# A change to a kernel

A Trainium2 kernel in Tile. Each change is traced through the code before it is run; then its result is given, and at the end why.

## The inputs

From the reference program:

~~~python
D_MODEL = 1024
BATCH = 1
SEQ = 512
DEPTH = 2
GRID_W = 64
CTX_LEN = 256
N_MIXERS = 2
GLA_HEADS = 4
GLA_DK = D_MODEL // 2
GLA_DV = D_MODEL
GLA_DK_HEAD = GLA_DK // GLA_HEADS
GLA_DV_HEAD = GLA_DV // GLA_HEADS
GLA_LOW_RANK = 16
GLA_GATE_NORM = 16.0
GLA_CHUNK = 64
ROPE_BASE = 10000.0
NA_HEADS = 16
NA_HEAD_DIM = D_MODEL // NA_HEADS
NA_KH = 8
NA_KW = 16
D_FF = 2816
CONV_W = 3
EPS = 1e-6
BLOCK = 128
MLA_HEADS = 8
MLA_NOPE = 64
MLA_ROPE = 32
MLA_V = 64
MLA_Q_RANK = 384
MLA_KV_RANK = 256
SB_HEADS = 8
SB_DIM = 64
RET_HEADS = 8
RET_DK = 64
RET_DV = 64
BRANCH_WIDTH = 512
N_BRANCH = 3
D_FF_2 = 4 * D_MODEL
IN_SIZES = (MLA_Q_RANK, MLA_KV_RANK, MLA_ROPE,
            SB_HEADS * SB_DIM, SB_HEADS * SB_DIM, SB_HEADS * SB_DIM,
            RET_HEADS * RET_DK, RET_HEADS * RET_DK, RET_HEADS * RET_DV, RET_HEADS * RET_DV,
            N_BRANCH * D_MODEL)
D_IN = sum(IN_SIZES)
_drawn_inputs = setup_inputs
def setup_inputs(seed=0):
    out = dict(first_inputs(seed))
    for name, value in second_inputs(seed + 1).items():
        if name != "x":
            out[name + "_2"] = value
    return out
def setup_inputs(seed=0):
    import zlib
    import numpy as np
    out = dict(_drawn_inputs(seed))
    spreads = {}
    factors = {'norm1_g': 4.853,
     'norm2_g': 4.669,
     'ffn_conv_b': 7.171,
     'gla_a_b': 4.37,
     'gla_norm_g': 8.0,
     'na_rpb': 8.0,
     'norm_mix_g_2': 2.799,
     'mla_q_norm_g_2': 8.0,
     'mla_kv_norm_g_2': 8.0,
     'ret_norm_g_2': 6.805,
     'final_norm_g_2': 8.12,
     'norm_mlp_g_2': 5.118}
    for name, (base, spread) in spreads.items():
        noise = np.random.default_rng([zlib.crc32(name.encode()), seed]).standard_normal(out[name].shape)
        drawn = base * np.exp(spread * noise) if base else spread * noise
        out[name] = __import__('jax').numpy.asarray(drawn.astype(out[name].dtype))
    for name, factor in factors.items():
        out[name] = (out[name] * factor).astype(out[name].dtype)
    return out
~~~

## The kernel

This version passes the check below. Parts that the changes do not touch are left out, as marked.

~~~python
from contextlib import ExitStack
import numpy as np
import concourse.bass as bass
import concourse.tile as tile
from concourse import mybir
F32 = mybir.dt.float32
F32R = mybir.dt.float32r
U32 = mybir.dt.uint32
I32 = mybir.dt.int32
AF = mybir.ActivationFunctionType
ALU = mybir.AluOpType
AX = mybir.AxisListType
PSUM = bass.MemoryType.PSUM
P = 128
NL = 512
NC = 256
NT = NL + NC
KD = 8
EPS = 1e-6
NEG = -1.0e30
VEC = {}
# ... lines 22 to 37 left out
        ("ident", P), ("ones", P), ("invr", 1), ("invm", 1), ("sgr", 1), ("sgm", 1), ("pio2", 1),
        ("uf", P), ("ub", P), ("ident2", P),
        ("mask_sb", P), ("blk64", P), ("tri_sb", P), ("neg_sb", P), ("neg_mla", P), ("nones", P),
    ):
        CON[name] = (off, n)
        off += n
    return off
NCON = _con_layout()
NCON0 = CON["uf"][0]
SEGS = (8, 7, 7)
T2 = 16
# ... lines 49 to 54 stand in the diff
GF = (0.95, 1.2)
LEVELS = (64, 32, 16, 8, 4, 2, 1)
def _constants():
    i = np.arange(P)
    row, col = i[:, None], i[None, :]
    c = np.zeros((P, NCON), np.float32)
    def put(name, a):
        o, n = CON[name]
        c[:, o:o + n] = a
    put("ident", np.eye(P))
# ... lines 65 to 89 left out
    sg = np.where((i // 32) % 2 == 0, -1.0, 1.0)[:, None]
    rope = np.stack([np.cos(ang.astype(np.float64)), sg * np.sin(ang.astype(np.float64))], 1)
# ... lines 92 to 122 left out
def _lay_out(inp):
# ... lines 124 to 126 left out
    out["cT"] = np.ascontiguousarray(g["ctx"][0].reshape(NC, KD, P).transpose(2, 1, 0))
    c2 = np.stack([g["c"][0], g["c_ctx"]], 0)
    out["c2"] = np.ascontiguousarray(c2.reshape(2, KD, P).transpose(2, 1, 0)).reshape(P, 16)
    aw, ab = [], []
    for l in range(2):
        w = g["ada_w"][l].reshape(KD, P, 6, KD, 4, 32)
        b = g["ada_b"][l].reshape(6, KD, P)
        for va, vb in ((1, 0), (2, 3), (4, 5)):
# ... lines 135 to 138 left out
            else:
                aw.append(s.transpose(0, 1, 4, 2, 3, 5).reshape(KD, P, 2048))
            ab.append(np.concatenate([b[va], b[vb]], 0).T)
    out["ada_w"] = np.ascontiguousarray(np.stack(aw, 0))
# ... lines 143 to 166 left out
    out["gla_wo"] = _wt(g["gla_w_out"][0], 8, P)
    for l in range(2):
        out[f"ffn_in{l}"] = _wt(g["ffn_w_in"][l], 8, P)
        wo = g["ffn_w_out"][l]
        c0 = 0
        for s, n in enumerate(SEGS):
            out[f"ffn_out{l}{s}"] = _wt(wo[c0 * P:(c0 + n) * P], n, P)
# ... lines 174 to 176 left out
    out["na_wo"] = _wt(g["na_w_out"][0], 8, P)
# ... lines 178 to 199 left out
def weave(main, filler, scale=1.0):
    debt = 0.0
    for w in main:
        debt += w * scale
        while debt > 0:
            c = next(filler, None)
            if c is None:
                debt = 0.0
                break
            debt -= c
def mixed(main, side, every):
    t = 0.0
    for w in main:
        yield w
        t += w
        if t >= every:
            t -= every
            c = next(side, None)
            if c is not None:
                yield c
def drain(gen):
    for _ in gen:
        pass
class Net:
    def __init__(self, tc, io):
# ... lines 225 to 231 stand in the diff
        return self.ps.tile([P, 1024], F32, tag="s2", bufs=2, name="s2")
    def mm(self):
        return self.ps.tile([P, 512], F32, tag="mm", bufs=self.nmm, name="mm")
    def con(self, name):
        o, n = CON[name]
        if o >= NCON0:
            b, t = self.cst2
            return t[:, o - b:o - b + n]
        return self.cst[:, o:o + n]
    def load_con(self, pool, first, last, queue=None):
# ... lines 242 to 245 left out
    def vec(self, name, j, n=1):
        o, _ = VEC[name]
# ... lines 248 to 252 left out
    def exp_ln(self, after=None):
# ... lines 254 to 262 left out
    def prefetch(self, *srcs):
        self.ready = [self.weight(s, s.shape[-1]) for s in srcs]
    def weight(self, src, n):
        nc = self.nc
        if self.ready:
            return self.ready.pop(0)
        st = self.W.tile([P, 1024], F32, tag="wst", bufs=2, name="wst")
        nc.sync.dma_start(out=st[:, :n], in_=src)
        hi = self.W.tile([P, 1024], F32R, tag="whi", bufs=3, name="whi")
        lo = self.W.tile([P, 1024], F32R, tag="wlo", bufs=3, name="wlo")
        nc.scalar.activation(out=hi[:, :n], in_=st[:, :n], func=AF.Copy)
        nc.vector.tensor_tensor(out=lo[:, :n], in0=st[:, :n], in1=hi[:, :n].bitcast(F32), op=ALU.subtract)
        return hi, lo
    def split(self, hi, lo, src):
        self.nc.scalar.activation(out=hi, in_=src, func=AF.Copy)
        self.nc.vector.tensor_tensor(out=lo, in0=src, in1=hi.bitcast(F32), op=ALU.subtract)
    def mm3(self, outs, whi, wlo, xs, first, last):
        nc = self.nc
        for o, (xh, xl) in zip(outs, xs):
            nc.tensor.matmul(o, whi, xh, start=first, stop=False)
        for o, (xh, xl) in zip(outs, xs):
            nc.tensor.matmul(o, whi, xl, start=False, stop=False)
        for o, (xh, xl) in zip(outs, xs):
            nc.tensor.matmul(o, wlo, xh, start=False, stop=last)
    def setup(self, ctx):
        tc, nc, io = self.tc, self.nc, self.io
        ent = ctx.enter_context
        self.C = ent(tc.tile_pool(name="const", bufs=1))
        self.W = ent(tc.tile_pool(name="wts", bufs=1))
# ... lines 292 to 295 left out
    def rstd(self, out, acc, n, feats, ps=None):
        nc = self.nc
        for o in range(0, n, 512):
            e = min(n, o + 512)
            z = self.mm()[:, :e - o] if ps is None else ps[:, o:e]
# ... lines 301 to 303 left out
    def gada(self, sg, pool, tags, lag=0):
        nc, io = self.nc, self.io
        ps = self.ps.tile([P, 512], F32, tag="ad", bufs=1, name="ad")
        steps = [(kc, half) for kc in range(KD) for half in range(2)]
        st = []
        for i in range(len(steps) + lag):
            if i < len(steps):
                kc, half = steps[i]
                t = self.sb(pool, [P, 1024], *tags[i % len(tags)])
                nc.sync.dma_start(out=t, in_=io["ada_w"][sg - 1, kc, :, half * 1024:(half + 1) * 1024])
                st.append(t)
            if i >= lag:
                kc, half = steps[i - lag]
                for gg in range(2):
                    g = 2 * half + gg
                    nc.tensor.matmul(ps[32 * g:32 * g + 32, :], self.scT[:, kc, :],
# ... lines 320 to 323 left out
        nc.vector.transpose(out=t[:, :512], in_=ps)
        m = self.C.tile([P, 16, 2], F32, name=f"mod{sg}")
        b = self.vec("ada_b", 16 * sg, 16).unsqueeze(2).to_broadcast([P, 16, 2])
        nc.vector.tensor_tensor(out=m, in0=t[:, :512].rearrange("p (j r) -> p j r", r=32)[:, :, 0:2], in1=b, op=ALU.add)
        self.mod[sg] = m
    def ada0(self, pool, tags):
        nc, io = self.nc, self.io
        ps = self.ps.tile([P, 512], F32, tag="ad", bufs=1, name="ad")
# ... lines 332 to 340 left out
        m = self.mod[0] = self.C.tile([P, 16, 2], F32, name="mod0")
        gs = self.C.tile([P, 8, 2], F32, name="gs0")
        yield gs
        for q in range(4):
            for kc in range(KD):
                for g in range(4):
                    o = (kc % 2) * 512 + g * P
                    nc.tensor.matmul(ps[32 * g:32 * g + 32, q * P:q * P + P], self.scT[:, kc, :],
                                     st[4 * q + kc // 2][:, o:o + P], start=(kc == 0), stop=(kc == KD - 1),
                                     skip_group_check=True)
            t = self.sb(pool, [P, NT], "gl", 2)[:, :P]
            nc.vector.transpose(out=t, in_=ps[:, q * P:q * P + P])
# ... lines 353 to 357 left out
            nc.vector.scalar_tensor_tensor(out=gs[:, J], in0=m[:, J], scalar=1.0,
# ... lines 359 to 363 left out
    def gains(self, sg, half, gname, l):
        nc = self.nc
        gs = self.C.tile([P, 8, 2], F32, name=f"gs{sg}")
        g = self.vec(gname, 8 * l, 8).unsqueeze(2).to_broadcast([P, 8, 2])
        nc.vector.scalar_tensor_tensor(out=gs, in0=self.mod[sg][:, 8 * half:8 * half + 8, :], scalar=1.0, in1=g,
                                       op0=ALU.add, op1=ALU.mult)
        return gs
    def sumsq(self, pool, x, k, parts, tags):
        nc = self.nc
        lo, hi = min(p[0] for p in parts), max(p[1] for p in parts)
        acc = self.sb(pool, [P, hi], *tags["acc"])
        for j in range(k):
            sq = self.sb(pool, [P, hi], *tags["sq"]) if j else acc
            for p in parts:
# ... lines 378 to 381 left out
    def token_rstd(self, pool, x, parts, tags, ps=None):
        lo, hi = min(p[0] for p in parts), max(p[1] for p in parts)
        self.exp_ln()
        acc = self.sumsq(pool, x, KD, parts, tags)
        rs = self.sb(tags.get("keep", pool), [P, hi], *tags["rs"])
        self.rstd(rs[:, lo:hi], acc[:, lo:hi], hi - lo, 1024, ps)
        return rs
    def modulate(self, pool, x, gs, sh, shoff, hh, hl, parts, tags, perm=False, rs=None):
        nc = self.nc
        hi = max(p[1] for p in parts)
        if rs is None:
            rs = self.token_rstd(pool, x, parts, tags)
        for j in range(KD):
            t = self.sb(pool, [P, hi], *tags["sq"])
            for a, b, r in parts:
                nc.vector.scalar_tensor_tensor(out=t[:, a:b], in0=x[:, j, a:b], scalar=gs[:, j, r:r + 1], in1=rs[:, a:b],
                                               op0=ALU.mult, op1=ALU.mult)
            for a, b, r in parts:
                bias = sh[:, shoff + j, r:r + 1]
                u, h, l = t[:, a:b], hh[:, j, a:b], hl[:, j, a:b]
                if perm and a == NC:
                    u = u.rearrange("p (r b c) -> p b r c", r=8, b=4)
                    h, l = (z.rearrange("p (b r c) -> p b r c", b=4, r=8) for z in (h, l))
                    nc.scalar.activation(out=h, in_=u, func=AF.Identity, bias=bias)
                    nc.scalar.activation(out=t[:, a:b], in_=t[:, a:b], func=AF.Identity, bias=bias)
                    nc.vector.tensor_tensor(out=l, in0=u, in1=h.bitcast(F32), op=ALU.subtract)
                else:
                    nc.scalar.activation(out=h, in_=u, func=AF.Identity, bias=bias)
                    nc.vector.scalar_tensor_tensor(out=l, in0=u, scalar=bias, in1=h.bitcast(F32), op0=ALU.add,
                                                   op1=ALU.subtract)
    def modulate0(self, pool, x, gs, sh, shoff, hh, hl, parts, tag, js):
        nc = self.nc
        for j in js:
            u = self.sb(pool, [P, NT], *tag)
            for a, b, r in parts:
                sc, bi = gs[:, j, r:r + 1], sh[:, shoff + j, r:r + 1]
                nc.scalar.activation(out=hh[:, j, a:b], in_=x[:, j, a:b], func=AF.Identity, scale=sc, bias=bi)
                nc.gpsimd.tensor_scalar(out=u[:, a:b], in0=x[:, j, a:b], scalar1=sc, scalar2=bi, op0=ALU.mult,
                                        op1=ALU.add)
            lo, hi = min(p[0] for p in parts), max(p[1] for p in parts)
            nc.vector.tensor_tensor(out=hl[:, j, lo:hi], in0=u[:, lo:hi], in1=hh[:, j, lo:hi].bitcast(F32),
                                    op=ALU.subtract)
    def start(self, x):
        nc, io = self.nc, self.io
        c2 = self.C.tile([P, KD, 2], F32, name="c2")
        nc.sync.dma_start(out=c2, in_=io["c2"].rearrange("p (k r) -> p k r", r=2))
        nc.gpsimd.dma_start(out=self.cst, in_=io["con"][:, :NCON0])
        nc.gpsimd.dma_start(out=self.vecs, in_=io["vecs"])
        for j in range(0, KD, 2):
            nc.sync.dma_start(out=x.t[j // 2][:, :, NC:NT], in_=io["xT"][:, j:j + 2, :])
            nc.scalar.dma_start(out=x.t[j // 2][:, :, 0:NC], in_=io["cT"][:, j:j + 2, :])
        self.scT = self.C.tile([P, KD, 32], F32, name="scT")
# ... lines 434 to 439 stand in the diff
        next(ada0)
        w3 = [self.weight(io["gla_a1"][0, 0], 512), self.weight(io["gla_qkr"][0, 0], 1024)]
        gs0 = next(ada0)
        w3.append(self.weight(io["gla_qkr"][4, 0], 1024))
        xs = [[(hh[:, k, NC:NT], hl[:, k, NC:NT]), (hh[:, k, 0:NC], hl[:, k, 0:NC])] for k in range(KD)]
        u = pool.tile([64, NT], F32, name="u")
        nc.vector.memset(u, 1.0)
        accs = [(self.mm(), self.mm())] + [(t[:, :512], t[:, 512:]) for t in (self.s2(), self.s2())]
        def first(js):
            for k in js:
                for i, ((pl, pc), (whi, wlo)) in enumerate(zip(accs, w3)):
                    m = P if i else 64
                    self.mm3([pl[:m, :], pc[:m, :NC]], whi[:, m * k:m * k + m], wlo[:, m * k:m * k + m], xs[k],
                             k == 0, k == KD - 1)
        for q in range(5):
            if q < 4:
                next(ada0)
                for j in range(2 * q, 2 * q + 2):
                    nc.vector.tensor_tensor(out=x[:, j, :], in0=x[:, j, :], in1=rs, op=ALU.mult)
                self.modulate0(pool, x, gs0, self.mod[0], 8, hh, hl, [(0, NC, 1), (NC, NT, 0)], ("E", 3),
# ... lines 460 to 470 left out
        for d in range(2):
            nc.scalar.activation(out=u[32 * d:32 * d + 16, NC:NT], in_=pl[32 * d:32 * d + 16, :], func=AF.Copy)
            nc.scalar.activation(out=u[32 * d:32 * d + 16, 0:NC], in_=pc[32 * d:32 * d + 16, :NC], func=AF.Copy)
        self.tap("u", u)
        def proj(piece):
            whi, wlo = self.weight(io["gla_qkr"][piece, 0], 1024)
            pl, pc = self.mm(), self.mm()
            for k in range(KD):
                self.mm3([pl, pc[:, :NC]], whi[:, P * k:P * k + P], wlo[:, P * k:P * k + P], xs[k], k == 0, k == KD - 1)
                if k < KD - 1:
                    yield 0.98
            return pl, pc
# ... lines 483 to 485 left out
        def qk_proj(h):
            qk = QK[h] = self.sb(pool, [P, 2, NT], "qk", 2)
            raw = self.sb(pool, [P, 2, NL], "rw", 2)
            for i, sc in ((0, P ** -0.5), (1, 1.0)):
                pl, pc = accs[1 + i] if h == 0 else (yield from proj(h + 4 * i))
                nc.scalar.activation(out=raw[:, i, :], in_=pl, func=AF.Copy, scale=sc)
                nc.scalar.activation(out=qk[:, i, 0:NC], in_=pc[:, :NC], func=AF.Copy, scale=sc)
                yield 0.98
            sw = self.sb(pool, [P, 2, NL], "rw", 2)
            for b in range(4):
                s = b ^ 1
                nc.scalar.dma_start(out=sw[32 * b:32 * b + 32], in_=raw[32 * s:32 * s + 32])
            cs = rope[:, 0:1, :].to_broadcast([P, 2, NL])
            sn = rope[:, 1:2, :].to_broadcast([P, 2, NL])
            nc.vector.tensor_tensor(out=qk[:, :, NC:NT], in0=raw, in1=cs, op=ALU.mult)
            nc.gpsimd.tensor_tensor(out=sw, in0=sw, in1=sn, op=ALU.mult)
            nc.vector.tensor_tensor(out=qk[:, :, NC:NT], in0=qk[:, :, NC:NT], in1=sw, op=ALU.add)
            self.tap(f"qk{h}", qk)
        def v_proj(h):
            v = V[h] = self.sb(pool, [P, 6, 256], "v", 1)
            w2 = [self.weight(io["gla_v"][h, i], 1024) for i in range(2)]
            for n2 in range(3):
                pv = self.mm()
                for m in range(2):
                    n = 2 * n2 + m
                    for k in range(KD):
                        whi, wlo = w2[k // 4]
                        ws = slice(256 * (k % 4), 256 * (k % 4) + 256)
                        o = pv[:, 256 * m:256 * m + 256]
                        xh, xl = hh[:, k, n * P:n * P + P], hl[:, k, n * P:n * P + P]
                        nc.tensor.matmul(o, xh, whi[:, ws], start=(k == 0), stop=False)
                        nc.tensor.matmul(o, xh, wlo[:, ws], start=False, stop=False)
                        nc.tensor.matmul(o, xl, whi[:, ws], start=False, stop=(k == KD - 1))
# ... lines 519 to 525 left out
        def r_proj(h):
            sr = SR[h] = self.sb(pool, [P, 2, NT], "sr", 1)
            for i in range(2):
                pl, pc = yield from proj(8 + 2 * h + i)
                self.act(out=sr[:, i, NC:NT], in_=pl, func=AF.Silu)
                self.act(out=sr[:, i, 0:NC], in_=pc[:, :NC], func=AF.Silu)
                yield 0.98
            self.exp_ln()
        def gates(h, B):
            bc = B["bc"] = self.sb(pool, [P, 2, NT], "bc", 1)
            ls = []
            for d in range(2):
                z = self.s2()
# ... lines 539 to 541 left out
                l = self.sb(pool, [P, NT], "gl", 2)
# ... lines 543 to 556 left out
        def level_e(ln, bc, qk):
# ... lines 558 to 560 left out
            def half(t, s):
# ... lines 562 to 568 left out
            nc.vector.tensor_tensor(out=half(E[:, 1, :], 0), in0=bm, in1=half(b, 0), op=ALU.subtract)
            nc.vector.tensor_tensor(out=half(E[:, 1, :], 1), in0=cm, in1=half(c, 1), op=ALU.subtract)
# ... lines 571 to 573 left out
        def decays(d, B, qk):
            f = self.sb(pool, [P, 2, NT], "F", 2)
            bd = B["bc"][:, d, :]
# ... lines 577 to 584 left out
            B["F", d], B["dec", d] = f, dec
        def intra(h, B):
            yield from gates(h, B)
            qk, bc = QK[h], B["bc"]
            A = B["A"] = self.sb(pool, [P, 6, P], "A", 1)
            ap_ = self.s2()
# ... lines 591 to 593 left out
            nc.vector.tensor_tensor(out=A, in0=chunks(ap_[:, :NT]),
# ... lines 595 to 597 left out
            for ln in range(len(LEVELS)):
                if ln + 1 < len(LEVELS):
                    Es.append(level_e(ln + 1, bc, qk))
                if ln in (3, 5):
                    decays((ln - 3) // 2, B, qk)
                E = Es[ln]
                lp = self.s2()
# ... lines 605 to 607 left out
                nc.vector.copy_predicated(A, lev[:, ln:ln + 1, :].bitcast(U32).to_broadcast([P, 6, P]),
                                          chunks(lp[:, :NT]))
                yield 3.0
            self.tap(f"A{h}", A)
        def inter(h, B):
            qk, A, v, sr = QK[h], B["A"], V[h], SR[h]
            S, kts = [], []
            for d in range(2):
                tp = self.s2()
                for n in range(6):
                    nc.tensor.transpose(tp[:, n * P:n * P + P], B["F", d][:, 1, n * P:n * P + P], self.con("ident"))
                kt = self.sb(pool, [P, NT], "gl", 2)
                nc.scalar.activation(out=kt, in_=tp[:, :NT], func=AF.Copy)
                kts.append(kt)
                yield 1.0
            for d in range(2):
                order = (0, 1, 2, 3, 4, 5) if d == 0 else (1, 0, 5, 4, 3, 2)
                states = {order[0]: None}
                for i, n in enumerate(order[:5]):
                    if i % 4 == 0:
                        dp = self.s2()
# ... lines 629 to 633 left out
                    else:
                        nc.vector.scalar_tensor_tensor(out=s, in0=states[n], scalar=B["dec", d][:, n:n + 1], in1=o,
# ... lines 636 to 639 left out
            y = B["y"] = self.sb(pool, [P, 2, NT], "y", 1)
            for n0, cnt in ((0, 4), (4, 2)):
                op = self.s2()
                w = cnt * P
                t0 = n0 * P
                for dv in range(2):
                    for m in range(cnt):
                        n = n0 + m
                        o = op[:, 512 * dv + m * P:512 * dv + m * P + P]
                        terms = [(v[:, n, P * dv:P * dv + P], A[:, n, :])]
                        for d in range(2):
                            if S[d][n] is not None:
                                terms.append((S[d][n][:, P * dv:P * dv + P], B["F", d][:, 0, n * P:n * P + P]))
# ... lines 653 to 655 left out
                yh = y[:, :, t0:t0 + w]
                ov = op.rearrange("p (e t) -> p e t", e=2)[:, :, :w]
                nc.vector.tensor_copy(yh, ov)
                sq = self.sb(pool, [P, 2, NT], "E", 3)
                nc.scalar.activation(out=sq[:, :, :w], in_=yh, func=AF.Square)
                nc.vector.tensor_tensor(out=sq[:, 0, :w], in0=sq[:, 0, :w], in1=sq[:, 1, :w], op=ALU.add)
                yield 3.0
                rs = self.sb(pool, [P, NT], "gl", 2)
                self.rstd(rs, sq[:, 0, :w], w, 256, self.s2())
                nc.vector.tensor_tensor(out=yh, in0=yh, in1=rs[:, :w].unsqueeze(1).to_broadcast([P, 2, w]), op=ALU.mult)
                for dv in range(2):
                    nc.vector.scalar_tensor_tensor(out=yh[:, dv, :], in0=yh[:, dv, :], scalar=self.vec("gla_norm_g", dv),
                                                   in1=sr[:, dv, t0:t0 + w], op0=ALU.mult, op1=ALU.mult)
        def ada():
            for sg in range(1, 6):
                yield from self.gada(sg, pool, (("aw", AW),), AW - 1)
# ... lines 672 to 677 stand in the diff
            B = {}
# ... lines 679 to 707 stand in the diff
                    pv = o.rearrange("p (b r c) -> p r b c", b=4, r=8)
                    xv, xo = (t.rearrange("p (r b c) -> p r b c", r=8, b=4) for t in (x[:, n, a:b], perm[:, n, :]))
                    for b4 in range(4):
                        nc.vector.scalar_tensor_tensor(out=xo[:, :, b4], in0=pv[:, :, b4], scalar=gsc, in1=xv[:, :, b4],
                                                       op0=ALU.mult, op1=ALU.add)
# ... lines 713 to 718 stand in the diff
        mod = self.mod[sg]
        def proj(piece):
            outs = [self.mm() for _ in parts]
            whi, wlo = self.weight(io[f"ffn_in{l}"][piece, 0], 1024)
            for k in range(KD):
                self.mm3([o[:, :b - a] for o, (a, b, r) in zip(outs, parts)], whi[:, P * k:P * k + P],
                         wlo[:, P * k:P * k + P], [(hh[:, k, a:b], hl[:, k, a:b]) for a, b, r in parts],
                         k == 0, k == KD - 1)
            return outs
        c0 = 0
        for s, cnt in enumerate(SEGS):
            hid = []
            for n in range(c0, c0 + cnt):
                cv = self.sb(pool, [P, hi], *tcv)
                w0, w1, w2 = (self.vec("conv_w", 66 * l + 22 * i + n) for i in range(3))
                for o, (a, b, r) in zip(proj(n), parts):
# ... lines 735 to 741 left out
                for o, (a, b, r) in zip(proj(22 + n), parts):
                    nc.vector.tensor_tensor(out=cv[:, a:b], in0=o[:, :b - a], in1=cv[:, a:b], op=ALU.mult)
                yh = self.sb(pool, [P, hi], *tyh, F32R)
                yl = self.sb(pool, [P, hi], *tyl, F32R)
                self.split(yh[:, lo:hi], yl[:, lo:hi], cv[:, lo:hi])
                hid.append((yh, yl))
            c0 += cnt
            self.block1_out(f"ffn_out{l}{s}", cnt, lambda k: hid[k][0], lambda k: hid[k][1], x, sg, 1, parts)
    def na(self, hh, hl, yh, yl, pool):
        nc, io = self.nc, self.io
        msk = pool.tile([P, 7, P], F32, name="namask")
        nc.scalar.dma_start(out=msk, in_=io["namask"].rearrange("p (n q) -> p n q", q=P))
        LAT, CTX = slice(NC, NT), slice(0, NC)
        KR = ((0, 2), (0, 3), (1, 4), (2, 4))
        BO = (0, 2, 2, 5)
        lat = [(hh[:, j, LAT], hl[:, j, LAT]) for j in range(KD)]
        ctx = [(hh[:, j, CTX], hl[:, j, CTX]) for j in range(KD)]
        qs, ks, vs, live = {}, {}, {}, {}
        def proj(p):
            q = qs[p] = [self.sb(pool, [P, NL], "q", 4, F32R) for _ in range(2)]
            k = ks[p] = [self.sb(pool, [P, NT], "k", 4, F32R) for _ in range(2)] + [self.sb(pool, [P, NT], "kl", 2, F32R)]
            half = (slice(0, 64), slice(64, 128))
            def keys(o, cols):
                for e, R in enumerate(half):
                    nc.scalar.activation(out=k[e][R, cols], in_=o[R], func=AF.Copy)
                for e, R in enumerate(half):
                    nc.vector.tensor_tensor(out=k[2][R, cols], in0=o[R], in1=k[e][R, cols].bitcast(F32), op=ALU.subtract)
            o = yield from self.gproj(io["na_qk"][p, 0], lat, KD)
            for e, R in enumerate(half):
                nc.scalar.activation(out=q[e][R], in_=o[R], func=AF.Copy, scale=0.125)
            for e, R in enumerate(half):
                nc.vector.scalar_tensor_tensor(out=q[e][half[1 - e]], in0=o[R], scalar=0.125, in1=q[e][R].bitcast(F32),
                                               op0=ALU.mult, op1=ALU.subtract)
            yield 0.65
            w = self.weight(io["na_qk"][8 + p, 0], 1024)
            o = yield from self.gproj(None, lat, KD, w=w)
            keys(o, LAT)
            yield 0.65
            o = yield from self.gproj(None, ctx, KD, w=w, n=NC)
            keys(o, CTX)
            for e, R in enumerate(half):
                nc.vector.tensor_copy(k[e][half[1 - e]], k[e][R].bitcast(F32))
            yield 0.33
            if p % 2 == 0:
                v = vs[p // 2] = self.sb(pool, [P, 6, 256], "v", 2)
                w2 = [self.weight(io["na_v"][p // 2, i], 1024) for i in range(2)]
                for n2 in range(3):
                    pv = self.mm()
                    for m in range(2):
                        n = 2 * n2 + m
                        o = pv[:, 256 * m:256 * m + 256]
                        for j in range(KD):
                            wh, wl = w2[j // 4]
                            ws = slice(256 * (j % 4), 256 * (j % 4) + 256)
                            xh, xl = hh[:, j, n * P:n * P + P], hl[:, j, n * P:n * P + P]
                            nc.tensor.matmul(o, xh, wh[:, ws], start=(j == 0), stop=False)
                            nc.tensor.matmul(o, xh, wl[:, ws], start=False, stop=False)
                            nc.tensor.matmul(o, xl, wh[:, ws], start=False, stop=(j == KD - 1))
                            if j < KD - 1:
                                yield 0.33
                        if m:
                            nc.scalar.activation(out=v[:, 2 * n2:2 * n2 + 2, :], func=AF.Copy,
                                                 in_=pv.rearrange("p (m e) -> p m e", m=2))
                        yield 0.33
# ... lines 806 to 819 left out
        def scores(h, b):
# ... lines 821 to 823 left out
            q, k, kl, bm = qs[p][e], ks[p][e], ks[p][2], live["bm"]
# ... lines 825 to 828 left out
            s = self.ps.tile([P, 512], F32, tag="sl", bufs=2, name="sl")
            c = sc[:, 256 * (b % 2):256 * (b % 2) + 256]
            for o, cols in ((s[:, :w], slice(NC + k0 * P, NC + k1 * P)), (c, CTX)):
# ... lines 832 to 841 left out
            pt = self.sb(pool, [P, 640], "P", 3)
            self.act(out=pt[:, :w], in_=S[:, :w], func=AF.Exp, bias=m[:, 0:1], accum_out=m[:, 2:3])
            self.act(out=pt[:, w:w + NC], in_=c, func=AF.Exp, bias=m[:, 0:1], accum_out=m[:, 3:4])
            nc.vector.tensor_tensor(out=m[:, 2:3], in0=m[:, 2:3], in1=m[:, 3:4], op=ALU.add)
            nc.vector.reciprocal(out=m[:, 2:3], in_=m[:, 2:3])
            nc.vector.tensor_scalar(out=pt[:, :w + NC], in0=pt[:, :w + NC], scalar1=m[:, 2:3], scalar2=None, op0=ALU.mult)
            live[h, b] = pt
        def trans(h, b):
            pt = live.pop((h, b))
            n = KR[b][1] - KR[b][0] + 2
            tp = self.ps.tile([P, 1024], F32, tag="tp", bufs=1, name="tp")
# ... lines 853 to 860 left out
        def mix(h, b):
            p, e = h // 2, h % 2
            if e == 0 and b == 0:
                live["po"] = self.ps.tile([P, 512], F32, tag="po", bufs=1, name="po")
# ... lines 865 to 870 left out
            if e == 1 and b == 3:
                self.split(yh[:, p, :], yl[:, p, :], po)
        def attend(h0):
            steps = [(h, b) for h in range(2 * h0, 2 * h0 + 2) for b in range(4)]
            for st in steps:
                live["q"].append(st)
                scores(*st)
                yield 1.0
                if len(live["q"]) > 2:
                    trans(*live["q"][-3])
                    yield 1.0
                if len(live["q"]) > 3:
                    mix(*live["q"][-4])
                    yield 1.0
# ... lines 885 to 896 stand in the diff
        mix(*q[-2])
        mix(*q[-1])
    def tables(self, keep, pool):
        nc, io = self.nc, self.io
        pos = self.sb(pool, [P, NL], "ta", TA, I32)
        nc.scalar.dma_start(out=pos, in_=io["pos"].to_broadcast([P, NL]))
        pf = self.sb(pool, [P, NL], "ta", TA)
        nc.vector.tensor_copy(pf, pos)
        magic = 12582912.0
        c1 = 6.28125
# ... lines 907 to 909 left out
        for name in ("r", "m"):
# ... lines 911 to 924 left out
            nc.vector.tensor_scalar(out=sn, in0=sn, scalar1=self.con("sg" + name), scalar2=None, op0=ALU.mult)
# ... lines 926 to 942 left out
    def refine(self, r, ps, feats, tmp):
# ... lines 944 to 946 left out
        nc.scalar.activation(out=v, in_=ps[:, :n], func=AF.Identity, scale=1.0 / feats, bias=self.eps)
# ... lines 948 to 950 left out
    def ma(self):
        return self.ps.tile([P, NL], F32, tag="ma", bufs=4, name="ma")
    def colsum(self, acc, tok=False):
        nc = self.nc
        ps = self.ma()
        if tok:
            for n in range(4):
                nc.tensor.matmul(ps[:, n:n + 1], acc[:, n * P:n * P + P], self.con("ones")[:, 0:1], start=True, stop=True)
            return ps[:, 0:4]
        nc.tensor.matmul(ps, self.con("ones"), acc, start=True, stop=True)
        return ps
    def rs(self, out, ps, feats, tmp):
        self.act(out=out, in_=ps, func=AF.Ln, scale=1.0 / feats, bias=self.eps)
        self.act(out=out, in_=out, func=AF.Exp, scale=-0.5)
        self.refine(out, ps, feats, tmp)
    def norm2(self, pool, x, g, xh, xl, first, proj, pre=None, toks=(False,)):
        nc = self.nc
        ta = lambda: self.sb(pool, [P, NL], "ta", TA)
        self.prefetch(*first)
        accs = [ta() for _ in range(1 + (pre is not None))]
        self.exp_ln()
        for j in range(KD):
# ... lines 973 to 975 left out
            for acc, sc in zip(accs, (1.0, None if pre is None else pre[:, j:j + 1])):
# ... lines 977 to 980 left out
        out = [[proj(0)]]
        for tok in toks:
            n = 4 if tok else NL
            r = self.sb(pool, [P, n], "rst", 1) if tok else self.sb(self.X, [P, n], "rsb", 1)
            if pre is None:
                self.rs(r, self.colsum(accs[0], tok), 1024, ta)
            else:
                r1, r2 = ta()[:, :n], ta()[:, :n]
                self.rs(r1, self.colsum(accs[0], tok), 1024, ta)
                nc.vector.tensor_tensor(out=r, in0=r1, in1=r1, op=ALU.mult)
                nc.vector.tensor_tensor(out=r, in0=r, in1=self.colsum(accs[1], tok), op=ALU.mult)
                self.rs(r2, r, 1024, ta)
# ... lines 993 to 1001 left out
    def gproj(self, src, xs, kc, col0=0, stride=P, m=P, w=None, n=NL):
        whi, wlo = w or self.weight(src, kc * stride)
# ... lines 1004 to 1017 left out
    def mix(self, l, x, xd, xh, xl, pool):
        nc, io = self.nc, self.io
# ... lines 1020 to 1026 left out
        def proj(piece):
            return self.fproj(io[f"w_in{l}"][piece, 0], xs, KD)
# ... lines 1029 to 1062 left out
        def scaled(out, ps, sc=None):
# ... lines 1064 to 1068 left out
        sb = []
# ... lines 1070 to 1153 left out
        half = (slice(0, 64), slice(64, 128))
# ... lines 1155 to 1181 left out
        def mla_scores(h, b):
# ... lines 1183 to 1193 left out
            B = slice(b * P, b * P + P)
# ... lines 1195 to 1247 left out
        fill = fill_a()
        weave(mla(), fill, FILL[0])
        drain(fill)
# ... lines 1251 to 1377 left out
        def ret_av(h, s):
# ... lines 1379 to 1383 left out
            if e == 1 and s == 3:
# ... lines 1385 to 1388 left out
                rs = ta()
                self.act(out=rs, in_=vp, func=AF.Ln, bias=self.eps)
                self.act(out=rs, in_=rs, func=AF.Exp, scale=-0.5)
                nc.vector.tensor_tensor(out=rs, in0=yp, in1=rs, op=ALU.mult)
# ... lines 1393 to 1395 left out
                nc.vector.scalar_tensor_tensor(out=rs, in0=rs, scalar=self.vec("ret_norm_g", 4 * l + p), in1=g,
                                               op0=ALU.mult, op1=ALU.mult)
                yc.append(out_pair(rs))
# ... lines 1399 to 1408 left out
        fill = fill_b()
        weave(stick(), fill, FILL[1])
        drain(fill)
        fill = fill_c(1, yb)
        weave(retention(), fill, FILL[2])
        drain(fill)
# ... lines 1415 to 1428 left out
    def mlp(self, l, x, xh, xl, pool):
        nc, io = self.nc, self.io
        xs = [(xh[:, k, :], xl[:, k, :]) for k in range(KD)]
        def proj(n):
            return self.fproj(io[f"w_up{l}"][n, 0], xs, KD)
        ahead, rsb = self.norm2(pool, x, self.vec("norm_mlp_g", 8 * l, 8), xh, xl,
                                [io[f"w_up{l}"][i, 0] for i in (0, 1)], proj)
        for s in range(4):
            hid = []
            for n in range(8):
                o = ahead.pop(0) if ahead else proj(8 * s + n)
                t = self.sb(pool, [P, NL], "tf", 4)
                nc.vector.scalar_tensor_tensor(out=t, in0=o, scalar=0.0, in1=rsb, op0=ALU.max, op1=ALU.mult)
                yh = self.sb(pool, [P, NL], "ty", 10, F32R)
                yl = self.sb(pool, [P, NL], "ta", TA, F32R)
                nc.gpsimd.tensor_tensor(out=t, in0=t, in1=t, op=ALU.mult)
                self.split(yh, yl, t)
                hid.append((yh, yl))
# ... lines 1447 to 1454 left out
class _Tokens:
    def __init__(self, ctx, lat):
        self.ctx, self.lat = ctx, lat
    def __getitem__(self, key):
        p, j, t = key
        if t.start >= NC:
            return self.lat[p, j, t.start - NC:t.stop - NC]
        return self.ctx[p, j, t]
def emit(tc, io):
    nc = tc.nc
    net = Net(tc, io)
    with ExitStack() as top:
        net.setup(top)
        LATP, CTXP = (NC, NT, 0), (0, NC, 1)
        with ExitStack() as b1:
            pool = lambda n: tc.tile_pool(name=n, bufs=1)
# ... lines 1471 to 1479 stand in the diff
                x = _Chunks([net.sb(G, [P, 2, NT], *t) for t in (("F", 2), ("F", 2), ("y", 1), ("sr", 1))])
                net.start(x)
                rs = net.token_rstd(G, x, [(0, NT)], dict(acc=("A", 1), rs=("bc", 1), sq=("gl", 2)))
                net.gla(x, rs, hh, hl, yd, G)
            X = top.enter_context(tc.tile_pool(name="x2", bufs=1, side="right"))
            net.X = X
            x2 = X.tile([P, KD, NL], F32, name="x2")
            for j in range(0, KD, 2):
                nc.scalar.dma_start(out=x2[:, j:j + 2, :], in_=io["xT"][:, j:j + 2, :])
            with ExitStack() as f:
                XC = f.enter_context(pool("XC"))
                xc = XC.tile([P, KD, NC], F32, name="xc")
                for j in range(0, KD, 2):
# ... lines 1493 to 1505 stand in the diff
                net.modulate(F, x, gs, net.mod[3], 8, hh, hl, [CTXP, LATP], tags, perm=True)
            with ExitStack() as f:
                N = f.enter_context(pool("N"))
                NY = f.enter_context(tc.tile_pool(name="NY", bufs=1, side="right"))
                yh = NY.tile([P, KD, NL], F32R, name="nyh")
                yl = NY.tile([P, KD, NL], F32R, name="nyl")
# ... lines 1512 to 1519 stand in the diff
        with ExitStack() as b2:
            net.nmm = 3
            net.ps = b2.enter_context(tc.tile_pool(name="psum2", bufs=1, space=PSUM))
            H = b2.enter_context(tc.tile_pool(name="H2", bufs=1))
            xh = H.tile([P, KD, NL], F32R, name="xh")
            xl = H.tile([P, KD, NL], F32R, name="xl")
            TB = b2.enter_context(tc.tile_pool(name="TB", bufs=1))
            DR = b2.enter_context(tc.tile_pool(name="spill", bufs=1, space=bass.MemoryType.DRAM))
            xd = DR.tile([P, KD, NL], F32, name="xd")
            G = b2.enter_context(tc.tile_pool(name="G2", bufs=1))
            gs = net.gains(5, 0, "norm2_g", 1)
            parts = [(0, NL, 0)]
            net.modulate(G, x2, gs, net.mod[4], 8, xh, xl, parts, dict(sq=("ta", TA)), rs=rs)
            net.ffn(1, x2, xh, xl, 5, G, parts, ("tf", 4), ("ty", 10), ("ta", TA))
            net.tables(TB, G)
            for l in range(2):
                net.mix(l, x2, xd, xh, xl, G)
                net.mlp(l, x2, xh, xl, G)
            net.exp_ln()
            ta = lambda: net.sb(G, [P, NL], "ta", TA)
# ... lines 1540 to 1545 left out
            rs = ta()
            net.rs(rs, net.colsum(acc), 1024, ta)
            for j in range(KD):
                o = ta()
                nc.vector.scalar_tensor_tensor(out=o, in0=x2[:, j, :], scalar=net.vec("final_norm_g", j), in1=rs,
# ... lines 1551 to 1557 left out
    io = {}
    for name, a in arrays.items():
        io[name] = nc.dram_tensor(name, a.shape, mybir.dt.from_np(a.dtype), kind="ExternalInput").ap()
# ... lines 1561 to 1566 left out
~~~

## The check

Each version is built for the chip and then run in the instruction-level simulator with its race detector on. The run must end, and the outputs must be finite and agree with the reference within bounds. A version can fail by a data race, a semaphore race, a deadlock, NaN or inf, wrong values, a read of memory that it has not written, or a refusal by the build. The simulator fills memory that was never written with NaN and refuses most reads of bytes that still belong to an earlier tile. Tile gives a tile its slot at its first write; tiles of one tag take their slots in the order in which the code first writes them, while other ready work may be reordered; a deadlock over slots is found when the kernel is built.

## Change 1, to the kernel above

~~~diff
--- before.py
+++ after.py
@@ -49,6 +49,7 @@
 TA = 11
 TH = 10
 NAF = (1.24, 0.58)
+NAE = 0.35
 FILL = (0.9, 1.8, 1.2)
 AW = 4
 AEV = 2.5
@@ -225,7 +226,7 @@
         self.tc, self.nc, self.io = tc, tc.nc, io
         self.tap = lambda name, ap: None
         self.pre = self.other = None
-        self.ready = []
+        self.ready, self.begun = [], {}
     def sb(self, pool, shape, tag, bufs=1, dt=F32):
         return pool.tile(list(shape), dt, tag=tag, bufs=bufs, name=tag)
     def s2(self):
@@ -434,6 +435,11 @@
         nc.vector.memset(self.scT, 0.0)
         self.act(out=self.scT[:, :, 0:2], in_=c2, func=AF.Silu)
         self.mod = {}
+    def gla_alloc(self, n):
+        if n % 4 >= 2:
+            t = self.s2()
+            return [t[:, :512], t[:, 512:]]
+        return [self.mm(), self.ps.tile([P, 512], F32, tag="ad", bufs=1, name="ad") if n % 2 else self.mm()]
     def gla(self, x, rs, hh, hl, yd, pool):
         nc, io = self.nc, self.io
         ada0 = self.ada0(pool, [("aw", AW)] * AW + [("qk", 2)] * 2 + [("v", 1)] + [("rw", 2)] * 2)
@@ -672,6 +678,13 @@
         def seq(*g):
             for x in g:
                 yield from x
+        def reload():
+            for k in range(6):
+                t = self.sb(pool, [P, 1024], "aw", AW)
+                nc.sync.dma_start(out=t[:, :NT], in_=yd[:, k, :])
+                self.split(hh[:, k, :], hl[:, k, :], t[:, :NT])
+                yield 0.6
+        wo = lambda k: hh[:, k, :], lambda k: hl[:, k, :], [(NC, NT, 0), (0, NC, 1)]
         side = ada()
         drain(qk_proj(0))
         for h in range(4):
@@ -679,29 +692,37 @@
             fill = mixed(seq(v_proj(h), r_proj(h)), side, AEV)
             weave(intra(h, B), fill, GF[0])
             drain(fill)
-            fill = mixed(qk_proj(h + 1), side, AEV) if h < 3 else side
+            fill = mixed(qk_proj(h + 1), side, AEV) if h < 3 else seq(side, reload(), self.out_ahead(
+                "gla_wo", KD, *wo, 6, self.gla_alloc))
             weave(inter(h, B), fill, GF[1])
             drain(fill)
             if h < 3:
                 nc.gpsimd.dma_start(out=yd[:, 2 * h:2 * h + 2, :], in_=B["y"])
-        y = B["y"]
-        for h in range(3):
-            for dv in range(2):
-                k = 2 * h + dv
-                t = self.sb(pool, [P, 1024], "aw", AW)
-                nc.sync.dma_start(out=t[:, :NT], in_=yd[:, k, :])
-                self.split(hh[:, k, :], hl[:, k, :], t[:, :NT])
         for dv in range(2):
-            self.split(hh[:, 6 + dv, :], hl[:, 6 + dv, :], y[:, dv, :])
-    def block1_out(self, wname, K, hh, hl, x, sg, half, parts, perm=None):
-        nc, io = self.nc, self.io
+            self.split(hh[:, 6 + dv, :], hl[:, 6 + dv, :], B["y"][:, dv, :])
+    def out_step(self, wname, K, hh, hl, parts, n, ks, alloc=None):
+        if n not in self.begun:
+            outs = alloc(n) if alloc else [self.mm() for _ in parts]
+            self.begun[n] = outs, self.weight(self.io[wname][n, 0], K * P)
+        outs, (whi, wlo) = self.begun[n]
+        for k in ks:
+            self.mm3([o[:, :b - a] for o, (a, b, r) in zip(outs, parts)], whi[:, P * k:P * k + P], wlo[:, P * k:P * k + P],
+                     [(hh(k)[:, a:b], hl(k)[:, a:b]) for a, b, r in parts], k == 0, k == K - 1)
+        return outs
+    def out_ahead(self, wname, K, hh, hl, parts, cut, alloc=None):
+        for n in range(2):
+            self.out_step(wname, K, hh, hl, parts, n, (), alloc)
+        for k in range(cut):
+            for n in range(2):
+                self.out_step(wname, K, hh, hl, parts, n, (k,))
+                yield sum(0.65 * (b - a) / NL for a, b, r in parts)
+        self.cut = cut
+    def block1_out(self, wname, K, hh, hl, x, sg, half, parts, perm=None, alloc=None):
+        nc = self.nc
         gate = self.mod[sg]
+        begun = len(self.begun)
         for n in range(KD):
-            outs = [self.mm() for _ in parts]
-            whi, wlo = self.weight(io[wname][n, 0], K * P)
-            for k in range(K):
-                self.mm3([o[:, :b - a] for o, (a, b, r) in zip(outs, parts)], whi[:, P * k:P * k + P],
-                         wlo[:, P * k:P * k + P], [(hh(k)[:, a:b], hl(k)[:, a:b]) for a, b, r in parts], k == 0, k == K - 1)
+            outs = self.out_step(wname, K, hh, hl, parts, n, range(self.cut if n < begun else 0, K), alloc)
             for o, (a, b, r) in zip(outs, parts):
                 gsc = gate[:, 8 * half + n, r:r + 1]
                 if perm is not None:
@@ -713,6 +734,7 @@
                 else:
                     nc.vector.scalar_tensor_tensor(out=x[:, n, a:b], in0=o[:, :b - a], scalar=gsc, in1=x[:, n, a:b],
                                                    op0=ALU.mult, op1=ALU.add)
+        self.begun = {}
     def ffn(self, l, x, hh, hl, sg, pool, parts, tcv, tyh, tyl):
         nc, io = self.nc, self.io
         lo, hi = min(p[0] for p in parts), max(p[1] for p in parts)
@@ -885,12 +907,12 @@
         sc = self.ps.tile([P, 512], F32, tag="sc", bufs=1, name="sc")
         live["q"] = []
         drain(proj(0))
+        wo = lambda k: yh[:, k], lambda k: yl[:, k], [(0, NL, 0)]
         for p in range(8):
-            fill = proj(p + 1) if p < 7 else iter(())
-            weave(attend(p), fill, NAF[(p + 1) % 2])
+            fill = proj(p + 1) if p < 7 else self.out_ahead("na_wo", KD, *wo, 6)
+            weave(attend(p), fill, NAF[(p + 1) % 2] if p < 7 else NAE)
             drain(fill)
         q = live["q"]
-        self.prefetch(*(io["na_wo"][i, 0] for i in (0, 1)))
         trans(*q[-2])
         mix(*q[-3])
         trans(*q[-1])
@@ -1471,9 +1493,10 @@
             H = b1.enter_context(pool("H"))
             hh = H.tile([P, KD, NT], F32R, name="hh")
             hl = H.tile([P, KD, NT], F32R, name="hl")
+            ps1 = ExitStack()
+            net.nmm = 3
+            net.ps = ps1.enter_context(tc.tile_pool(name="psum1", bufs=1, space=PSUM))
             with ExitStack() as g:
-                net.nmm = 3
-                net.ps = g.enter_context(tc.tile_pool(name="psum1", bufs=1, space=PSUM))
                 G = g.enter_context(pool("G"))
                 DR = g.enter_context(tc.tile_pool(name="yspill", bufs=1, space=bass.MemoryType.DRAM))
                 yd = DR.tile([P, KD, NT], F32, name="yd")
@@ -1493,13 +1516,16 @@
                     nc.scalar.dma_start(out=xc[:, j:j + 2, :], in_=io["cT"][:, j:j + 2, :])
                 x = _Tokens(xc, x2)
                 F = f.enter_context(pool("F0"))
-                net.nmm = 8
-                net.ps = f.enter_context(tc.tile_pool(name="psum1", bufs=1, space=PSUM))
-                net.block1_out("gla_wo", KD, lambda k: hh[:, k, :], lambda k: hl[:, k, :], x, 1, 0, [LATP, CTXP])
+                net.block1_out("gla_wo", KD, lambda k: hh[:, k, :], lambda k: hl[:, k, :], x, 1, 0, [LATP, CTXP],
+                               alloc=net.gla_alloc)
                 gs = net.gains(2, 0, "norm2_g", 0)
                 tags = dict(acc=("acc", 1), rs=("rs", 1), sq=("cv", 3))
+                rs = net.token_rstd(F, x, [CTXP, LATP], tags)
+                ps1.close()
+                net.nmm = 8
+                net.ps = f.enter_context(tc.tile_pool(name="psum2", bufs=1, space=PSUM))
                 net.prefetch(*(net.io["ffn_in0"][i, 0] for i in (0, 22)))
-                net.modulate(F, x, gs, net.mod[1], 8, hh, hl, [CTXP, LATP], tags)
+                net.modulate(F, x, gs, net.mod[1], 8, hh, hl, [CTXP, LATP], tags, rs=rs)
                 net.ffn(0, x, hh, hl, 2, F, [LATP, CTXP], ("cv", 3), ("yh", 9), ("yl", 9))
                 gs = net.gains(3, 0, "norm1_g", 1)
                 net.prefetch(*(net.io["na_qk"][i, 0] for i in (0, 8)))
@@ -1512,8 +1538,6 @@
                 net.nmm = 2
                 with tc.tile_pool(name="psum2", bufs=1, space=PSUM) as net.ps:
                     net.na(hh, hl, yh, yl, N)
-                net.nmm = 8
-                with tc.tile_pool(name="psum3", bufs=1, space=PSUM) as net.ps:
                     net.block1_out("na_wo", KD, lambda k: yh[:, k], lambda k: yl[:, k], x2, 4, 0, [(0, NL, 0)], perm=x2)
                     net.prefetch(*(net.io["ffn_in1"][i, 0] for i in (0, 22)))
                     rs = net.token_rstd(N, x2, [(0, NL)], dict(acc=("P", 3), rs=("rsb", 1), sq=("T", 3), keep=X))
~~~

### Trace

1. The diff, hunk by hunk.
   - `NAE = 0.35`: a weave scale.
   - `self.ready, self.begun = [], {}`: new dict.
   - `gla_alloc`: tags s2, mm, ad in PSUM.
   - `reload` generator: tag aw, DRAM tile yd, `hh`/`hl` rows 0..5.
   - The h = 3 filler: `seq(side, reload(), out_ahead(..., 6, gla_alloc))`; the old reload block goes.
   - `out_step`, `out_ahead`, `block1_out`: the output projection can begin early, with `self.cut`.
   - `self.begun = {}` at the end.
   - `na`: `out_ahead("na_wo", ..., 6)` during `attend(7)`; its prefetch goes.
   - `emit`: psum1 moves to `ps1`, closed after `token_rstd`; psum2 with nmm = 8 follows. The na projection stays in na's PSUM pool with nmm = 2; psum3 goes.

2. Names and parsing. `wo = lambda k: hh[:, k, :], lambda k: ..., [...]` is a three-element tuple, because a lambda body ends at the comma. `*wo, 6, self.gla_alloc` then fills hh, hl, parts, cut, alloc. In `gla_alloc` the conditional covers only the second list element: n = 0 gives mm, mm; n = 1 gives mm, ad. `self.cut` is read only if `n < begun`. With an empty dict `begun` is 0, so the ffn calls never read it. This closes.

3. PSUM banks in psum1: s2 is [P,1024] F32, two banks, times 2 = 4; mm 3; ad 1. Total 8 of 8, and no new tag appears. For n = 2 and 3 the two halves of s2 are columns 0..511 and 512..1023, one bank each, so the latent group (512) and the context group (256) start in different banks. The Trainium skill's PSUM page says `first_mm` clears a whole bank on the quadrants written, so the groups had to be in separate banks, and they are.

4. Are there enough mm slots during `inter(3)`? `out_ahead` writes mm, mm (n = 0) and mm, ad (n = 1) at k = 0 and holds them. The printed `inter` takes `self.s2()` for tp, dp and op, and calls `self.rstd(rs, ..., w, 256, self.s2())`, whose `ps` argument bypasses `self.mm()`. The mm users `v_proj(3)` and `r_proj(3)` were drained before. The ad user `gada` ends with its transpose before `reload` starts, since `seq` exhausts `side` first. Lines 629 to 633 and 653 to 655 are left out, but their tiles dp and op are printed as s2. No holder of mm waits for a later mm.

5. Is `hh` overwritten while still needed? `reload` writes rows 0..5 of both `hh` and `hl`. Their readers are the projections through `xs` and `v_proj`; the last are in the drained filler of `intra(3)`. At h = 3 `qk_proj` is not called. `inter` reads neither `hh` nor `hl`. The writes are traced after the reads, so Tile orders them.

6. Is yd written before it is read? The write `nc.gpsimd.dma_start(out=yd[:, 2*h:2*h+2, :], in_=B["y"])` for h = 0, 1, 2 is traced at the end of each trip, before the h = 3 filler. `reload` reads k = 0..5, exactly those rows. The DMA page of the skill says that queues do not order two DMAs and that the completion semaphore must; yd is a pool tile, so that wait is generated. Rows 6 and 7 come from `B["y"]` after the drain.

7. The aw slots: four of [P,1024]. `gada` with lag 3 keeps at most four live and has finished. `reload` then takes k = 0..3 in four slots, and k = 4 waits for the two split reads of k = 0. Neither waits for anything later.

8. Accumulation flags. `out_ahead` runs k = 0..5 for n = 0 and 1: start on `k == 0`, no stop. `block1_out` has begun = 2, so n = 0 and 1 run `range(6, 8)`, with stop at k = 7. For n = 2..7 the range is 0..7. Every k is added once and no second start falls on an open group's bank: n = 2 and 3 use s2; n = 4 takes two mm slots, which needs n = 0 evacuated; n = 5 takes mm and ad, which needs n = 1; n = 6 and 7 take s2 after n = 2 and 3. All those evacuations are traced earlier.

9. Weights: whi and wlo have 3 slots, two held by n = 0 and 1. Between there and `block1_out` no `weight` call occurs in gla or na. n = 2 takes the third, n = 3 the one of n = 0, whose matmuls precede it. `self.ready` is empty at the start of each: the na_qk pair is popped by `proj(0)`, and the removed na_wo prefetch has no remaining consumer. Could `self.begun` holding all eight tuples keep slots busy? Releases depend on a tile's accessors, and `accs` and `w3` in the passing code are held the same way.

10. na: is yh complete for rows 0..5 when `out_ahead` reads it? Each attend makes 8 scores, index 8p to 8p+7. After the score of index i the mix of i−3 follows. Pair 5 ends at index 47, mixed after score 50, inside `attend(6)` (48..55). `attend(7)` starts at 56. Rows 0..5 are therefore split before the first matmul. Row 6 (index 55) is mixed after score 58 and row 7 in the tail, both before `range(6, 8)`. A cut of 7 would have depended on the weave; 6 does not.

11. na PSUM: mm 2, sl 2, sc 1, tp 2, po 1 = 8 banks. `out_ahead` holds both mm; `scores`, `trans` and `mix` show sl, sc, tp and po as their tiles. `proj(7)` was drained in the p = 6 trip. Afterwards n = 2 takes n = 0's slot once evacuated, and so on alternately; `token_rstd` on 512 tokens takes one mm. Slower perhaps, but without a cycle.

12. Pool lifetimes. `ps1` opens before G and closes while XC and F are open. PSUM and SBUF are separate memories, and no PSUM pool is opened between; psum2 opens only after psum1 has closed, so 8 banks are free. Before the close, `token_rstd` takes mm for two pieces (512 and 256) and writes `rs` in F. `modulate(..., rs=rs)` then skips its own call and reads that tile. The same bounds 0..768 are filled. Pool names repeated elsewhere already (psum1 and psum2 in the earlier version).

13. Operands: reload's split reads F32 SBUF by ScalarE and VectorE; the evacuations read one PSUM tensor each. Matmul outputs stay within a bank. No GpSimd operand is in PSUM. SBUF pools gain no tag.

14. Forecast: nothing found leads to a failure. The riskiest new access is the matmul on `yh[:, 5]` during `attend(7)`, closed by `mix(*live["q"][-4])` having reached index 47 in `attend(6)`. The non-nested close of `ps1` is the remaining doubt, together with the few unseen lines.

Verdict before the run: it passes the check (chance of passing: 88 in 100).

### Result

The version passed the check.

## Why change 1 passed

A near version read memory that it had not written, or went out of bounds:

~~~text
RuntimeError: Attempt to read data for sbuf tensor nyh_8338 (id: 718) accessed memory that's potentially conflicting with
  - E_3176 (line 230, 
~~~

From that version to this one:

~~~diff
--- before.py
+++ after.py
@@ -50,4 +50,5 @@
 TH = 10
 NAF = (1.24, 0.58)
+NAE = 0.35
 FILL = (0.9, 1.8, 1.2)
 AW = 4
@@ -909,6 +910,6 @@
         wo = lambda k: yh[:, k], lambda k: yl[:, k], [(0, NL, 0)]
         for p in range(8):
-            fill = proj(p + 1) if p < 7 else self.out_ahead("na_wo", KD, *wo, 7)
-            weave(attend(p), fill, NAF[(p + 1) % 2])
+            fill = proj(p + 1) if p < 7 else self.out_ahead("na_wo", KD, *wo, 6)
+            weave(attend(p), fill, NAF[(p + 1) % 2] if p < 7 else NAE)
             drain(fill)
         q = live["q"]
~~~

The easiest place to break is `out_ahead` in `attend(7)`. Tile orders a read only after writes traced before it, so a `yh` row must be split before the filler's `mm3` reads it. Row 5 closes at index 47 (h = 11, b = 3). `mix(*live["q"][-4])` reaches it after score 50, in `attend(6)`. The cut of 6 reads rows 0 to 5 only. Row 6 closes at index 55, mixed after score 58, and is first read in `range(6, 8)`.

The near version's cut of 7 put row 6 into the filler. Twelve yields of 0.65 (7.8) precede its first read. At scale 1.24, six main yields give 7.44 and seven give 8.68, so that read is traced at the seventh yield, just after score 58. The mix of index 55 runs before the ninth. The matmul therefore read row 6 unwritten, and the message names `nyh_8338` on bytes conflicting with `E_3176`, likely the earlier gla pool's E tile. The message does not name the row; the count does.

The rule of trace order comes from the code and Tile's tracking of accesses; the refusal comes from the message. `NAE` also slows the filler: at 0.35 a thirteenth item would come only at main yield 23, after that mix. Cut 7 with `NAE` is not run. The cut of 6 closes the hazard at either pace.

On a chip. No chip run of this version is shown, and a pass in the simulator leaves that open.

The trace in hindsight. The forecast was right. Step 10 decided it: index 47 is mixed after score 50, index 55 after score 58, and "A cut of 7 would have depended on the weave", which the near version's failure bears out. It did not run the weave itself; at 1.24 the row 6 read falls at main yield 7, before the mix. The result settles, for the build and simulator, the doubt over the non-nested close of `ps1` (step 12), the slots kept in `self.begun` (step 9) and the two mm slots in na (step 11). Steps 4 and 11 rested partly on left-out lines of `inter`, `scores`, `trans` and `mix`; step 9's slot release rested on likeness to `accs` and `w3`.

To carry over. When a filler generator reads rows that the main generator is still producing, run the weave by hand with its scale and find at which main yield the last row read is written. A cut whose rows are all complete before the filler starts holds at any pace.
